# A change to a kernel

A Trainium2 kernel in raw Bass. Each change is traced through the code before it is run; then its result is given, and at the end why.

## The inputs

From the reference program:

~~~python
D_MODEL = 1024
BATCH = 1
SEQ = 2048
DEPTH = 1
HEAD_DIM = 64
DIFF_V_DIM = 2 * HEAD_DIM
DIFF_HEADS = D_MODEL // (2 * DIFF_V_DIM)
SB_HEAD_DIM = HEAD_DIM
SB_HEADS = D_MODEL // (2 * SB_HEAD_DIM)
MIX_WIDTH = DIFF_HEADS * DIFF_V_DIM + SB_HEADS * SB_HEAD_DIM
DIFF_QK = DIFF_HEADS * 2 * HEAD_DIM
DIFF_V = DIFF_HEADS * DIFF_V_DIM
SB_QKV = SB_HEADS * SB_HEAD_DIM
IN_COLS = 2 * DIFF_QK + DIFF_V + 3 * SB_QKV
ROPE_DIM = HEAD_DIM // 4
ROPE_THETA = 500000.0
D_FF = ((8 * D_MODEL // 3 + 255) // 256) * 256
Q_BLOCK = 128
NORM_EPS = 1e-5
kernel_name = "hybrid_diffattn_stickbreaking_swiglu"
_drawn_inputs = setup_inputs
def setup_inputs(seed: int = 0) -> dict:
    key = jax.random.key(seed)
    ks = jax.random.split(key, 18)
    f32 = jnp.float32
    def nrm(k, shape, scale):
        return jax.random.normal(k, shape, f32) * scale
    def gain(k, shape):
        return 1.0 + 0.02 * jax.random.normal(k, shape, f32)
    x = jax.random.normal(ks[0], (BATCH, SEQ, D_MODEL), f32)
    offset = jax.random.randint(ks[1], (BATCH, 1), 0, 1024, dtype=jnp.int32)
    positions = offset + jnp.arange(SEQ, dtype=jnp.int32)[None, :]
    return {
        "x": x,
        "positions": positions,
        "norm_attn_g": gain(ks[2], (DEPTH, D_MODEL)),
        "w_in": nrm(ks[3], (DEPTH, D_MODEL, IN_COLS), D_MODEL ** -0.5),
        "lambda_q1": nrm(ks[4], (DEPTH, HEAD_DIM), 0.1),
        "lambda_k1": nrm(ks[5], (DEPTH, HEAD_DIM), 0.1),
        "lambda_q2": nrm(ks[6], (DEPTH, HEAD_DIM), 0.1),
        "lambda_k2": nrm(ks[7], (DEPTH, HEAD_DIM), 0.1),
        "diff_subln_g": gain(ks[8], (DEPTH, DIFF_V_DIM)),
        "sb_norm_g": gain(ks[9], (DEPTH, SB_HEAD_DIM)),
        "w_out": nrm(ks[10], (DEPTH, MIX_WIDTH, D_MODEL), MIX_WIDTH ** -0.5),
        "norm_ffn_g": gain(ks[11], (DEPTH, D_MODEL)),
        "w_gate": nrm(ks[12], (DEPTH, D_MODEL, D_FF), D_MODEL ** -0.5),
        "w_up": nrm(ks[13], (DEPTH, D_MODEL, D_FF), D_MODEL ** -0.5),
        "w_down": nrm(ks[14], (DEPTH, D_FF, D_MODEL), D_FF ** -0.5),
        "final_norm_g": gain(ks[15], (D_MODEL,)),
    }
def setup_inputs(seed=0):
    import zlib
    import numpy as np
    out = dict(_drawn_inputs(seed))
    spreads = {}
    factors = {'lambda_k1': 3.969,
     'lambda_q2': 4.241,
     'diff_subln_g': 5.965,
     'sb_norm_g': 4.571,
     'norm_ffn_g': 4.836,
     'final_norm_g': 2.862}
    for name, (base, spread) in spreads.items():
        noise = np.random.default_rng([zlib.crc32(name.encode()), seed]).standard_normal(out[name].shape)
        drawn = base * np.exp(spread * noise) if base else spread * noise
        out[name] = __import__('jax').numpy.asarray(drawn.astype(out[name].dtype))
    for name, factor in factors.items():
        out[name] = (out[name] * factor).astype(out[name].dtype)
    return out
~~~

## The kernel

This version passes the check below. Parts that the changes do not touch are left out, as marked.

~~~python
import math
from contextlib import ExitStack
import numpy as np
import concourse.bass as bass
from concourse import mybir
F32 = mybir.dt.float32
F32R = mybir.dt.float32r
BF16 = mybir.dt.bfloat16
I32 = mybir.dt.int32
ALU = mybir.AluOpType
ACT = mybir.ActivationFunctionType
AX = mybir.AxisListType
ds = bass.ds
P = 128
# ... lines 15 to 22 left out
BLK = 512
# ... lines 24 to 56 left out
def add_parts(pool, sums_dram, sums_stored, n, tiles, part_of):
    lane, op, group = n % 2, n // 2 % SUM_OPS, n // (2 * SUM_OPS)
    f, done = 2 * group + lane, SUM_OPS * group + op
    if f >= tiles:
# ... lines 61 to 71 left out
def phase_project(nc, D, sums_dram, sums_stored, ident, ident_bf, causal, strict, qk_scratch, v_scratch, H, first_free):
    ctx = ExitStack()
    with ctx:
# ... lines 75 to 140 left out
        block = ctx.enter_context(nc.Block())
        @block.sync
        def _(sp):
# ... lines 144 to 176 left out
            sp.dma_start(raw_causal[:, 1, :], D["strict"]).then_inc(causal_loaded, 16)
# ... lines 178 to 231 left out
        @block.gpsimd
        def _(pool):
# ... lines 234 to 249 left out
            pool.tensor_copy(strict[:], raw_causal[:, 1, :]).then_inc(masks_cast, 1)
# ... lines 251 to 258 left out
            for cols in (slice(0, SEQ // 2), slice(SEQ // 2, SEQ)):
                cos, sin = cosT[:, cols], sinT[:, cols]
                chain(pool.tensor_copy(cos, cos.bitcast(I32)))
                chain(pool.tensor_scalar(cos, cos, invf[:, 0:1], 1.0, ALU.mult, ALU.mult))
                for table, quarter in ((sin, 0.0), (cos, 0.25)):
                    chain(pool.tensor_scalar(turns[:], cos, 1.0 / (2 * math.pi), quarter, ALU.mult, ALU.add))
                    chain(pool.tensor_scalar(turns[:], turns[:], MAGIC, -MAGIC, ALU.add, ALU.add))
                    chain(pool.tensor_scalar(part[:], turns[:], -TWO_PI[0], 1.0, ALU.mult, ALU.mult))
                    chain(pool.tensor_tensor(table, cos, part[:], ALU.add))
                    chain(pool.tensor_scalar(part[:], turns[:], -TWO_PI[1], 1.0, ALU.mult, ALU.mult))
                    chain(pool.tensor_tensor(table, table, part[:], ALU.add))
                    chain(pool.tensor_scalar(part[:], turns[:], -TWO_PI[2], quarter * 2 * math.pi,
                                             ALU.mult, ALU.add))
# ... lines 272 to 275 left out
        @block.scalar
# ... lines 277 to 385 left out
        @block.vector
        def _(dve):
            def variance(g):
                own = slice(2 * g, 2 * g + 2)
                dve.wait_ge(squared, 2 * g + 2)
                dve.tensor_scalar(var[:, own], sumsq[:, own], 1.0 / D_MODEL, EPS, ALU.mult, ALU.add).then_inc(var_ready, 1)
            def scale_row(t):
# ... lines 393 to 396 left out
                dve.scalar_tensor_tensor(out=row, in0=row, scalar=rstd[:, t:t + 1], in1=g_row[:], op0=ALU.mult,
                                         op1=ALU.mult).then_inc(scaled, 1)
# ... lines 399 to 407 left out
            def plain_lo(o):
# ... lines 409 to 411 left out
                dve.scalar_tensor_tensor(out=out_lo[:, b, :], in0=bank[o % BLOCKS][:], scalar=SCALE if kind_of(n) == "sq" else 1.0,
                                         in1=out_hi[:, b, :].bitcast(F32), op0=ALU.mult, op1=ALU.subtract).then_inc(unit_done, 1)
            def rotated_lo(o):
# ... lines 415 to 417 left out
                slot = (slice(None), b % 2, slice(None))
                dve.wait_ge(raw_copied, rot + 1)
                dve.tensor_tensor(turned_qk[slot], raw_qk[slot], cos, ALU.mult).then_inc(dve_chain, 1)
                dve.wait_ge(swapped[b % 2], 32 * (rot // 2 + 1))
                link(dve, dve_chain, rot * 2 + 2, dve.tensor_tensor(swapped_qk[slot], swapped_qk[slot], sin, ALU.mult))
                dve.tensor_tensor(turned_qk[slot], turned_qk[slot], swapped_qk[slot], ALU.add).then_inc(summed, 1)
# ... lines 424 to 426 left out
                dve.tensor_tensor(out_lo[:, b, :], turned_qk[slot], out_hi[:, b, :].bitcast(F32), ALU.subtract).then_inc(unit_done, 1)
# ... lines 428 to 477 left out
        @block.tensor
# ... lines 479 to 532 left out
CHUNK = 1024
CHUNK_TILES = CHUNK // P
PAIRS_OF_MAPS = 8
DIFF_PAIRS = 4
# ... lines 537 to 541 left out
def place_of(banks, tile):
    return next((b, tiles.index(tile)) for b, tiles in enumerate(banks) if tile in tiles)
def runs_of(tiles):
    cuts = [0] + [n for n in range(1, len(tiles)) if tiles[n] != tiles[n - 1] + 1] + [len(tiles)]
    return [(a, tiles[a], b - a) for a, b in zip(cuts, cuts[1:])]
def segments(big, small, c):
    if c == 0:
        return [dict(tile=big, key_tile=big + 1 - CHUNK_TILES, tiles=CHUNK_TILES, at=0, two=big >= CHUNK_TILES,
                     opens=True, closes=big < CHUNK_TILES)]
    rest = big + 1 - CHUNK_TILES
    found = [dict(tile=big, key_tile=0, tiles=rest, at=0, two=True, opens=False, closes=True)]
    if small is not None:
        found.append(dict(tile=small, key_tile=0, tiles=small + 1, at=rest, two=False, opens=True, closes=True))
    return found
def cols_of(seg):
    return slice(seg["at"] * P, (seg["at"] + seg["tiles"]) * P)
# ... lines 558 to 569 left out
def rows_of(p):
    rows = (p % DIFF_PAIRS) * COLS
    return (2 * GROUP + rows, 3 * GROUP + rows, rows) if p < DIFF_PAIRS else (rows, GROUP + rows, rows)
# ... lines 573 to 585 left out
def load_values(sp, v, v_scratch, p, done, above=0):
    first = rows_of(p)[2]
    sp.dma_start(v[:], v_scratch[p // DIFF_PAIRS, 1 - above:SEQ + 1 - above, first:first + COLS].rearrange("(k p) n -> p k n", p=P))\
      .then_inc(done, 16)
def score_matmuls(pe, z, query, k, m, segs, mask=None):
    for bank in range(2):
        for seg in segs:
            a, b = max(seg["at"], 4 * bank), min(seg["at"] + seg["tiles"], 4 * bank + 4)
# ... lines 594 to 602 left out
def attention_programs(nc, ctx, qk_scratch, v_scratch, lambdas_dram, g_mix_dram, g_mix, ident, ident_bf, causal, strict,
                    mix_scratch, H, F, ffn_inputs):
    memory = ExitStack()
    with memory:
        sb = lambda n, s, d=F32: memory.enter_context(nc.sbuf_tensor(n, s, d))
# ... lines 608 to 614 left out
        work = [sb(f"h_work{k}", [P, CHUNK]) for k in range(4)]
        more = sb("h_more", [P, 6 * CHUNK + P])
        attn_t = [sb(f"h_attn_t{u}", [P, CHUNK]) for u in range(2)]
# ... lines 618 to 628 left out
        total, inverse, factor = (sb(f"h_{n}", [P, 4]) for n in ("total", "inverse", "factor"))
        neg_lam = sb("h_neglam", [P, 1])
        lambdas, lam_prod = squares[:, 0:4, :], squares[:, 4:6, :]
        lam_dot, lam_exp = sb("h_lamdot", [P, 2]), sb("h_lamexp", [P, 2])
        sb("h_pad", [P, (-nc.sbuf_base % LINE) // 4])
        attn_t += [sb(f"h_attn_t{u}", [P, CHUNK]) for u in (2, 3)]
        lifted = [sb(f"h_lifted{s}", [P, GROUP]) for s in range(2)]
        v_step = [sb("h_vstep0", [P, TOK_TILES, COLS])]
        assert nc.sbuf_base <= H["free"]
        probs = [[w[:] for w in work], [more[:, k * CHUNK:(k + 1) * CHUNK] for k in range(4)]]
        behind_probs = 4 * CHUNK + P
        attn = [more[:, behind_probs + u * CHUNK:behind_probs + (u + 1) * CHUNK] for u in range(2)]
        masked = more[:, 0:CHUNK]
        gated = [more[:, k * CHUNK:(k + 1) * CHUNK] for k in (2, 3)]
        v_step.append(more[:, behind_probs:behind_probs + TOK_TILES * COLS].rearrange("p (t n) -> p t n", n=COLS))
        ring = [memory.enter_context(nc.psum_tensor(f"h_z{s}", [P, CHUNK], F32)) for s in range(3)]
        o_bank = [memory.enter_context(nc.psum_tensor(f"h_o{s}", [P, GROUP], F32)) for s in range(2)]
        outer, inner = H["outer"], H["inner"]
        stored = [sem(f"h_stored{s}") for s in range(2)]
        names = ["scored", "maxed", "exped", "shifted", "weighed", "scaled", "combined",
                 "transposed", "evacuated", "applied", "lambda_loaded", "lambda_ready", "lambda_chain", "g_loaded",
                 "squared", "pool_chain", "normed", "least", "summed", "inverted"]
        D = {n: sem(f"h_d_{n}") for n in names}
        names = ["scored", "gated", "scanned", "transposed", "stepped", "evacuated", "applied", "zero_ready",
                 "lifted", "laid", "summed", "norm_chain", "normed", "g_ready"]
        S = {n: sem(f"h_s_{n}") for n in names}
        o_copied = sem("h_o_copied")
        rounds, stats = [], [0, 0, 0]
        for p in range(DIFF_PAIRS):
            for r, (big, small) in enumerate(ROUNDS):
                two = big >= CHUNK_TILES
                rounds.append(dict(p=p, r=r, big=big, small=small, two=two, n=len(rounds), set=len(rounds) % 2,
                                   first_step=stats[0], first_unit=stats[1], twos=stats[2], steps=4 if two else 2,
                                   units=2 if two else 1))
                stats = [stats[0] + (4 if two else 2), stats[1] + (2 if two else 1), stats[2] + two]
        diff_steps, diff_units = stats[0], stats[1]
        units_through = lambda p: sum(R["units"] for R in rounds if R["p"] <= p)
        def step(R, k):
            m, c = divmod(k, 2) if R["two"] else (k, 0)
            return dict(m=m, c=c, g=R["first_step"] + k, z=k % 2, segs=segments(R["big"], R["small"], c))
        def unit(R, u):
            a = R["first_unit"] + u
            return dict(a=a, buf=a % 2, segs=segments(R["big"], R["small"], u), maps=(u, 2 + u) if R["two"] else (0, 1))
        last_unit = {R["first_unit"] + R["units"] - 1: R for R in rounds}
        owner = {R["first_unit"] + u: (R, u) for R in rounds for u in range(R["units"])}
        def query_of(s):
            return lambda m, part, tile: q_last[s][:, m, part, :] if tile == TOK_TILES - 1 \
                else q_main[s][:, m, part, tile * P:(tile + 1) * P]
        def stat(seg, m, c):
            return 2 * m + c if seg["two"] else 4 + m
        sticks, pieces = [], []
        for p in range(DIFF_PAIRS, PAIRS_OF_MAPS):
            for r, (big, small) in enumerate(ROUNDS):
                for c in range(2 if big >= CHUNK_TILES else 1):
                    i = len(pieces)
                    segs = segments(big, small, c)
                    closes = {(2, 1): 0, (4, 1): 1, (6, 1): 2, (8, 0): 3}.get((r, c))
                    pieces.append(dict(p=p, r=r, c=c, i=i, segs=segs, steps=(2 * i, 2 * i + 1), closes=closes,
                                       use=None if closes is None else 4 * p + closes))
                    sticks += [dict(m=m, e=2 * i + m, z=m, slot=(2 * i + m) % 4, buf=2 * ((i + 1) % 2) + m, segs=segs)
                               for m in range(2)]
        pieces_through = lambda p: sum(1 for t in pieces if t["p"] <= p)
        piece_at = lambda i: pieces[i] if 0 <= i < len(pieces) else None
        closing_at = lambda i: pieces[i] if 0 <= i < len(pieces) and pieces[i]["closes"] is not None else None
        closed_by = lambda use: use - 4 * DIFF_PAIRS
        scores_in, turned_in, held_by, place = {}, {}, [None, None, None], 0
# ... lines 695 to 710 stand in the diff
            def between(i):
# ... lines 712 to 729 stand in the diff
                load_queries(sp, q_last[s], qk_scratch, p, LAST_TILE, SEQ, 0, late_keys[s])
                load_keys(sp, k_st[s], qk_scratch, p, HALF_SEQ, SEQ, late_keys[s])
                load_keys(sp, k_st[s], qk_scratch, p, 0, HALF_SEQ, early_keys[s])
                load_queries(sp, q_main[s], qk_scratch, p, INNER[1], LAST_TILE, INNER[1], outer[s])
                load_queries(sp, q_main[s], qk_scratch, p, 0, INNER[0], 0, outer[s])
                load_values(sp, v_sb[s], v_scratch, p, values[s])
                if p >= DIFF_PAIRS:
                    load_values(sp, v_step[s], v_scratch, p, values[s], above=1)
                load_queries(sp, q_main[s], qk_scratch, p, INNER[0], INNER[1], INNER[0], inner[s])
            def store(p):
                if p < DIFF_PAIRS:
                    sp.wait_ge(D["normed"], 4 * (p + 1))
                else:
                    sp.wait_ge(S["normed"], 4 * (p - DIFF_PAIRS + 1))
                sp.dma_start(mix_scratch[:, p * COLS:(p + 1) * COLS].rearrange("(t p) n -> p t n", p=P), heads_out[p % 2][:])\
                  .then_inc(stored[p % 2], 16)
            sp.dma_start(lambdas[:], lambdas_dram).then_inc(D["lambda_loaded"], 16)
            sp.dma_start(g_mix[:], g_mix_dram).then_inc(D["g_loaded"], 16)
            load(1)
            sp.wait_ge(D["pool_chain"], 2)
            sp.dma_start(v_scratch[1, 0, :].rearrange("(p n) -> p n", p=P), no_value[:]).then_inc(H["v_stored"][0], 16)
            for p in range(PAIRS_OF_MAPS):
                if p < DIFF_PAIRS:
                    sp.wait_ge(D["applied"], units_through(p))
                else:
                    sp.wait_ge(S["applied"], pieces_through(p))
                if p + 2 == DIFF_PAIRS:
                    for i in range(2):
                        sp.wait_ge(H["v_stored"][i], 16 * (TOK_TILES + 1 - i))
                if p + 2 < PAIRS_OF_MAPS:
                    load(p + 2)
                elif p == PAIRS_OF_MAPS - 2:
                    load_ahead(sp, F, *ffn_inputs)
                else:
                    ahead()
                store(p)
                if p == PAIRS_OF_MAPS - 2:
                    sp.wait_ge(stored[0], 16 * (PAIRS_OF_MAPS // 2))
                    sp.wait_ge(stored[1], 16 * (PAIRS_OF_MAPS // 2 - 1))
                    sp.dma_start(F["natural"][:, :, 0:MIX_AHEAD], by_block(mix_scratch)[0][:, :, 0:MIX_AHEAD])\
                      .then_inc(F["mix_loaded"], 16)
            behind()
            sp.wait_ge(stored[1], 16 * (PAIRS_OF_MAPS // 2))
        def tensor(pe, ahead, last_lay=False):
            def scores(R, k):
                t, s, use = step(R, k), R["p"] % 2, R["p"] // 2 + 1
                if R["r"] == 0 and k == 0:
                    pe.wait_ge(late_keys[s], 96 * use)
                if R["r"] == 0 and k == 1:
                    pe.wait_ge(early_keys[s], 32 * use)
                if R["r"] == 1 and k == 0:
                    pe.wait_ge(outer[s], 128 * use)
                if R["r"] == 5 and k == 0:
                    pe.wait_ge(inner[s], 64 * use)
                if t["g"] >= 2:
                    pe.wait_ge(D["exped"], t["g"] - 1)
                score_matmuls(pe, ring[t["z"]], query_of(s), k_st[s], t["m"], t["segs"], (ident_bf, causal))\
                    .then_inc(D["scored"], 1)
            def turn(R, u):
                t = unit(R, u)
                pe.wait_ge(D["combined"], t["a"] + 1)
                pe.wait_ge(D["evacuated"], t["a"])
                for j in range(CHUNK_TILES):
                    mm = pe.transpose(ring[2][:, j * P:(j + 1) * P], attn[t["buf"]][:, j * P:(j + 1) * P], ident[:])
                mm.then_inc(D["transposed"], 1)
            def apply(R, u):
# ... lines 796 to 799 left out
                for seg in t["segs"]:
# ... lines 801 to 804 left out
                    for j in range(seg["tiles"]):
                        n = seg["at"] + j
                        mm = pe.matmul(o_bank[use % 2][:, at * COLS:(at + 1) * COLS],
                                       attn_t[t["buf"]][:, n * P:(n + 1) * P], v_sb[s][:, seg["key_tile"] + j, :],
                                       start=(seg["opens"] and j == 0),
                                       stop=(seg["closes"] and j == seg["tiles"] - 1))
                mm.then_inc(D["applied"], 1)
            def diff(j, breaking):
                R, u = owner.get(j, (None, 0))
                if R is not None:
                    scores(R, 2 * u)
                if j - LAG in owner:
                    turn(*owner[j - LAG])
                if R is not None:
                    scores(R, 2 * u + 1)
                if j - TAIL in owner:
                    apply(*owner[j - TAIL])
                breaking()
            def stick_scores(t, m):
# ... lines 824 to 832 left out
                slot, holder = scores_in[e]
# ... lines 834 to 837 left out
                score_matmuls(pe, ring[slot], query_of(s), k_st[s], m, t["segs"]).then_inc(S["scored"], 1)
            def stick_turn(step):
                e = step["e"]
                slot, holder = turned_in[e]
                pe.wait_ge(S["scanned"], e + 1)
                if holder is None:
                    pe.wait_ge(D["evacuated"], diff_units)
                else:
                    pe.wait_ge(S[holder[0]], holder[1])
                for j in range(CHUNK_TILES):
                    mm = pe.transpose(ring[slot][:, j * P:(j + 1) * P], work[step["slot"]][:, j * P:(j + 1) * P], ident[:])
                mm.then_inc(S["transposed"], 1)
            def stick_apply(t):
                s = t["p"] % 2
                if t["r"] == 0 and t["c"] == 0:
                    pe.wait_ge(S["stepped"], 4 * (t["p"] - DIFF_PAIRS + 1))
                pe.wait_ge(S["evacuated"], t["steps"][1] + 1)
                for seg in t["segs"]:
                    b, at = place_of(DIFF_BANKS, seg["tile"])
                    use = 4 * t["p"] + b
                    for j in range(seg["tiles"]):
# ... lines 859 to 861 left out
                        for m in range(2):
                            own = slice(m * HEAD_DIM, (m + 1) * HEAD_DIM)
                            mm = pe.matmul(o_bank[use % 2][own, at * P:(at + 1) * P], v_step[s][:, seg["key_tile"] + j, own],
                                           attn_t[sticks[t["steps"][m]]["buf"]][:, n * P:(n + 1) * P],
                                           start=(seg["opens"] and j == 0),
                                           stop=(seg["closes"] and j == seg["tiles"] - 1))
# ... lines 868 to 875 left out
            def breaking(i):
# ... lines 877 to 880 left out
                for m in range(2):
                    if turning is not None:
                        stick_turn(sticks[turning["steps"][m]])
                    if turning is pieces[-1] and m == 0:
# ... lines 885 to 890 left out
            if last_lay:
                lay(pieces[-1])
                return
            schedule(diff, breaking)
        def scalar(act, ahead, behind, last_settle=False):
            def exponential(R, k):
                t = step(R, k)
                act.wait_ge(D["maxed"], t["g"] + 1)
                if k < 2 and R["n"] >= 2:
                    before = rounds[R["n"] - 2]
                    act.wait_ge(D["combined"], before["first_unit"] + min(k + 1, before["units"]))
# ... lines 902 to 907 left out
            def evacuate(R, u):
# ... lines 909 to 912 left out
                act.activation(attn_t[t["buf"]][:], ring[2][:], ACT.Copy).then_inc(D["evacuated"], 1)
            def copy_bank(use, out, at, tiles, dim, p):
# ... lines 915 to 917 left out
                for first, tile, n in runs_of(tiles):
                    done = act.activation(out[:, tile:tile + n, at:at + dim], held[:, first:first + n, :], ACT.Copy)
                done.then_inc(o_copied, 1)
            def diff(j, breaking):
                ended = last_unit.get(j - 1)
                if ended is not None and ended["two"]:
                    act.wait_ge(D["shifted"], ended["twos"] + 1)
                    act.activation(weight[:], shift[:], ACT.Exp).then_inc(D["weighed"], 1)
                R, u = owner.get(j, (None, 0))
                if R is not None:
                    exponential(R, 2 * u)
                if j - LAG in owner:
                    evacuate(*owner[j - LAG])
                if R is not None:
                    exponential(R, 2 * u + 1)
                if j == 0:
                    act.wait_ge(D["lambda_ready"], 1)
                    act.activation(lam_exp[:], lam_dot[:], ACT.Exp).then_inc(D["lambda_ready"], 1)
                breaking()
                done = last_unit.get(j - TAIL)
                if done is not None and done["r"] in (2, 4, 6, 8):
                    act.wait_ge(D["applied"], j - TAIL + 1)
                    b = done["r"] // 2 - 1
                    copy_bank(4 * done["p"] + b, heads_out[done["p"] % 2], 0, DIFF_BANKS[b], COLS, done["p"])
# ... lines 942 to 948 left out
            def stick_evacuate(step):
                e = step["e"]
                act.wait_ge(S["transposed"], e + 1)
                if e == 0:
                    act.wait_ge(S["zero_ready"], 2)
                if e >= 4:
                    act.wait_ge(S["applied"], e // 2 - 1)
                elif e >= 2:
                    act.wait_ge(D["applied"], diff_units)
                act.activation(attn_t[step["buf"]][:], ring[turned_in[e][0]][:], ACT.Identity, bias=minus_one[:]).then_inc(S["evacuated"], 1)
# ... lines 959 to 985 left out
            if last_settle:
                settle(pieces[-1])
                return
            def after(now):
                if now == last_breaking:
                    ahead()
                if now == last_breaking + 3:
                    behind()
                for p in range(DIFF_PAIRS):
                    for tile in range(TOK_TILES):
                        if square_time(p, tile) != now:
                            continue
                        if tile == 0:
                            act.wait_ge(o_copied, 4 * (p + 1))
                        if p:
                            act.wait_ge(D["normed"], 4 * (p - 1) + tile // 4 + 1)
                        if TOK_TILES * p + tile >= 2:
                            act.wait_ge(D["squared"], TOK_TILES * p + tile - 1)
                        act.activation(junk[:, tile % 2, :], heads_out[p % 2][:, tile, :], ACT.Square, accum_out=sumsq[:, tile:tile + 1])\
                           .then_inc(D["squared"], 1)
            act.preload_act_table_set("natural_log_exp_and_others")
            schedule(diff, breaking, after)
            lift(pieces[-1])
        def vector(dve, ahead):
# ... lines 1010 to 1017 left out
                                             negate=True)
                done.then_inc(D["maxed"], 1)
            def lowest(R):
                least = neg_max[R["set"]]
                dve.wait_ge(D["maxed"], R["first_step"] + 4)
                dve.tensor_tensor(neg_all[:], least[:, 0:4:2], least[:, 1:4:2], ALU.min).then_inc(D["least"], 1)
            def invert(R):
                sums = both[R["set"]]
                if R["n"]:
                    dve.wait_ge(D["combined"], R["first_unit"])
                if R["two"]:
                    dve.wait_ge(D["summed"], R["twos"] + 1)
                    used = slice(0, 4 if R["small"] is not None else 2)
                else:
                    dve.wait_ge(D["exped"], R["first_step"] + R["steps"])
                    used = slice(2, 4)
                dve.reciprocal(inverse[:, used], sums[:, used]).then_inc(D["inverted"], 1)
            def combine(R, u):
                t = unit(R, u)
                one, other = t["maps"]
                dve.wait_ge(D["scaled"], t["a"] + 1)
                if t["a"] >= 2:
                    dve.wait_ge(D["transposed"], t["a"] - 1)
                for seg in t["segs"]:
                    cols = cols_of(seg)
                    by = factor[:, one:one + 1] if seg["two"] else inverse[:, 2:3]
                    done = dve.scalar_tensor_tensor(out=attn[t["buf"]][:, cols], in0=probs[R["set"]][one][:, cols], scalar=by,
                                                    in1=probs[R["set"]][other][:, cols], op0=ALU.mult, op1=ALU.add)
                done.then_inc(D["combined"], 1)
            def lambda_dots():
                pairs = lambdas[:].rearrange("p (m s) d -> p m s d", s=2)
                dve.wait_ge(D["lambda_loaded"], 16)
                link(dve, D["lambda_chain"], 1, dve.tensor_tensor(lam_prod[:], pairs[:, :, 0, :], pairs[:, :, 1, :], ALU.mult))
                dve.tensor_reduce(lam_dot[:], lam_prod[:], AX.X, ALU.add).then_inc(D["lambda_ready"], 1)
            def lambda_value():
                dve.wait_ge(D["lambda_ready"], 2)
                link(dve, D["lambda_chain"], 2,
                     dve.tensor_tensor(lam_dot[:, 0:1], lam_exp[:, 1:2], lam_exp[:, 0:1], ALU.subtract))
                link(dve, D["lambda_chain"], 3, dve.tensor_scalar(neg_lam[:], lam_dot[:, 0:1], -LAMBDA_INIT, None, ALU.add))
            def diff(j, breaking):
                if j == 1:
                    lambda_value()
                R, u = owner.get(j, (None, 0))
                ended = last_unit.get(j - 1)
                if R is not None:
                    maximum(R, 2 * u)
                if ended is not None and ended["two"]:
                    invert(ended)
                if R is not None:
                    maximum(R, 2 * u + 1)
                if j == 0:
                    lambda_dots()
                if j in last_unit and last_unit[j]["two"]:
                    lowest(last_unit[j])
                before, v = owner.get(j - 2, (None, 0))
                if before is not None and (v or not before["two"]):
                    combine(before, v)
                if ended is not None and ended["two"]:
                    combine(ended, 0)
                elif ended is not None:
                    invert(ended)
                breaking()
            def scan(e, t):
                m, held = e % 2, work[sticks[e]["slot"]]
                dve.wait_ge(S["gated"], e + 1)
                if e >= 4:
                    dve.wait_ge(S["transposed"], e - 3)
                for seg in t["segs"]:
                    begin, least = 1.0, zero[:].to_broadcast([P, seg["tiles"] * P])
                    if seg["opens"]:
                        least = masked[:, CHUNK - seg["tiles"] * P:]
                    if not seg["opens"]:
                        begin = work[sticks[e - 2]["slot"]][:, 0:1]
                        dve.wait_ge(S["scanned"], e - 1)
                    done = dve.tensor_tensor_scan(held[:, cols_of(seg)][:, ::-1], gated[m][:, cols_of(seg)][:, ::-1],
                                                  least[:, ::-1], begin, ALU.mult, ALU.max)
                done.then_inc(S["scanned"], 1)
            def sum_squares(t):
                dve.wait_ge(o_copied, t["use"] + 1)
                if closed_by(t["use"]):
                    dve.wait_ge(S["normed"], closed_by(t["use"]))
                dve.tensor_reduce(s_sumsq[:], squares[:], AX.X, ALU.add).then_inc(S["summed"], 1)
            def breaking(i):
                cur, closed = piece_at(i), closing_at(i - 5)
                if i == 0:
                    dve.memset(minus_one[:], -1.0).then_inc(S["zero_ready"], 1)
                    dve.memset(zero[:], 0.0).then_inc(S["zero_ready"], 1)
                    dve.wait_ge(D["combined"], diff_units)
                    dve.memset(masked[:, 0:CHUNK - P], 0.0).then_inc(S["zero_ready"], 1)
                    dve.tensor_scalar(masked[:, CHUNK - P:], strict[:], -1.0, -1.0, ALU.max, ALU.mult).then_inc(S["zero_ready"], 1)
                    dve.wait_ge(S["zero_ready"], 4)
                if cur is not None:
                    for e in cur["steps"]:
                        scan(e, cur)
                if closed is not None:
                    sum_squares(closed)
            def after(now):
                if now == last_breaking:
                    ahead()
            schedule(diff, breaking, after)
            return lambda: sum_squares(pieces[-1])
        def gpsimd(pool, another_sum):
            links = [0]
            def chain(instruction):
                links[0] += 1
                link(pool, D["pool_chain"], links[0], instruction)
            by_map = lambda t: t.rearrange("p (m c) -> p m c", c=2)
            wide = lambda t: t.unsqueeze(2).to_broadcast([P, 2, 2])
            def shifts(R):
                pool.wait_ge(D["least"], R["twos"] + 1)
                pool.tensor_tensor(by_map(shift[:]), wide(neg_all[:]), by_map(neg_max[R["set"]][:, 0:4]), ALU.subtract)\
                    .then_inc(D["shifted"], 1)
            def totals(R):
                pool.wait_ge(D["exped"], R["first_step"] + R["steps"])
                pool.wait_ge(D["weighed"], R["twos"] + 1)
                chain(pool.tensor_tensor(total[:], row_sum[R["set"]][:], weight[:], ALU.mult))
                pool.tensor_tensor(both[R["set"]][:, 0:2], total[:, 0:4:2], total[:, 1:4:2], ALU.add)\
                    .then_inc(D["summed"], 1)
            def factors(R):
                pool.wait_ge(D["inverted"], R["n"] + 1)
                if R["two"]:
                    chain(pool.tensor_tensor(by_map(factor[:]), by_map(weight[:]), wide(inverse[:, 0:2]), ALU.mult))
            def scale(R, u):
                t = unit(R, u)
                other = t["maps"][1]
                for seg in t["segs"]:
                    part = probs[R["set"]][other][:, cols_of(seg)]
                    by = factor[:, other:other + 1] if seg["two"] else inverse[:, 3:4]
                    done = pool.tensor_scalar(part, part, by, neg_lam[:, 0:1], ALU.mult, ALU.mult)
                done.then_inc(D["scaled"], 1)
            def diff(j, breaking):
                ended = last_unit.get(j - 1)
                if ended is not None:
                    if ended["two"]:
                        totals(ended)
                    factors(ended)
                    for u in range(ended["units"]):
                        scale(ended, u)
                if j in last_unit and last_unit[j]["two"]:
                    shifts(last_unit[j])
                breaking()
            def normalize(p, quarter):
                own = slice(4 * quarter, 4 * quarter + 4)
                part = heads_out[p % 2][:, own, :]
                pool.wait_ge(D["squared"], TOK_TILES * p + 4 * quarter + 4)
                chain(pool.tensor_scalar(var[:, own], sumsq[:, own], 1.0 / COLS, EPS, ALU.mult, ALU.add))
                chain(pool.tensor_tensor(rstd[:, own], var[:, own], exponent[:, own], ALU.pow))
                pool.tensor_tensor(part, part, rstd[:, own].unsqueeze(2).to_broadcast([P, 4, COLS]), ALU.mult)\
                    .then_inc(D["normed"], 1)
            def step_values(p, part):
                s, own = p % 2, slice(4 * part, 4 * part + 4)
                if part == 0:
                    pool.wait_ge(values[s], 16 * DIFF_PAIRS // 2 + 32 * (p // 2 - DIFF_PAIRS // 2 + 1))
                pool.tensor_tensor(v_step[s][:, own, :], v_step[s][:, own, :], v_sb[s][:, own, :], ALU.subtract).then_inc(S["stepped"], 1)
            def normalize_bank(t):
                closed = closed_by(t["use"])
                pool.wait_ge(S["summed"], closed + 1)
                link(pool, S["norm_chain"], 2 * closed + 1,
                     pool.tensor_scalar(s_var[:], s_sumsq[:], 1.0 / HEAD_DIM, EPS, ALU.mult, ALU.add))
                link(pool, S["norm_chain"], 2 * closed + 2,
                     pool.tensor_tensor(s_rstd[:], s_var[:], exponent[:, 0:HEADS], ALU.pow))
                for first, tile, n in runs_of(DIFF_BANKS[t["closes"]]):
                    own = heads_out[t["p"] % 2][:, tile:tile + n, :].rearrange("p t (m d) -> p (t m) d", d=HEAD_DIM)
                    by = s_rstd[:, 2 * first:2 * (first + n)].unsqueeze(2).to_broadcast([P, 2 * n, HEAD_DIM])
                    done = pool.tensor_tensor(own, own, by, ALU.mult)
# ... lines 1183 to 1187 left out
            def after(now):
                if 0 < now <= SUMS_ALL - SUMS_EARLY:
                    another_sum(now - 1)
                for p in range(DIFF_PAIRS):
                    for quarter in range(4):
                        if norm_time(p, quarter) == now:
                            normalize(p, quarter)
                for p in range(DIFF_PAIRS, PAIRS_OF_MAPS):
                    for part in range(4):
                        if now == (stepped_at(p) if p == DIFF_PAIRS else stepped_at(p) + part):
                            step_values(p, part)
                if now == diff_units + TAIL:
                    pool.wait_ge(D["g_loaded"], 16)
                    pool.tensor_scalar(g_mix[:, 0:DIFF_PAIRS], g_mix[:, 0:DIFF_PAIRS], 1.0 - LAMBDA_INIT, 1.0, ALU.mult, ALU.mult)\
                        .then_inc(S["g_ready"], 1)
            chain(pool.memset(exponent[:], -0.5))
            chain(pool.memset(no_value[:], 0.0))
            schedule(diff, breaking, after)
            normalize_bank(pieces[-1])
        return dict(sync=sync, tensor=tensor, scalar=scalar, vector=vector, gpsimd=gpsimd, o_copied=o_copied, last_heads=heads_out[1],
                    normed=S["normed"], banks=4 * DIFF_PAIRS, uses=4 * PAIRS_OF_MAPS, scanned=S["scanned"], steps=len(sticks), g_ready=S["g_ready"])
# ... lines 1209 to 1214 left out
STAGES = 3
# ... lines 1216 to 1219 left out
PAIRS_OF_BLOCKS = BLOCKS // 2
RUN = FT // 2
# ... lines 1222 to 1266 left out
def pieces_through(g):
    return 16 * (g // PIECES + 1)
# ... lines 1269 to 1278 left out
def ahead_buffers(nc, ctx, H, low):
# ... lines 1280 to 1289 left out
    pieces = stage + STAGES * row
    fourth_x = pieces + STAGES * half
# ... lines 1292 to 1324 left out
    F["piece"] = [at(f"piece{s}", [P, BLK], pieces + half * s if s < 3 else others + 2 * half) for s in range(PIECES)]
# ... lines 1326 to 1344 left out
def ffn_programs(nc, ctx, F, A, x, mix_scratch, w_stream, sums_dram, sums_stored, down_sums, down_stored, act_dram, combined,
# ... lines 1346 to 1348 left out
    with memory:
# ... lines 1350 to 1366 left out
        S = {n: sem(f"f_{n}") for n in names}
# ... lines 1368 to 1401 left out
        def sync(sp):
# ... lines 1403 to 1426 left out
            def store_act(b, f):
                sp.wait_ge(S["act_made"], FT * b + f + 1)
                for cell in (act_dram[b, f], combined[b // 2, twin_cell(b, f), f % RUN]):
                    sp.dma_start(cell, act_out[f % 2][:]).then_inc(act_stored[f % 2], 16)
            def load_piece(q, n):
# ... lines 1432 to 1442 left out
                cell = {"a11": act_dram[2 * q, r], "a12": act_dram[2 * q, RUN + r], "a22": act_dram[2 * q + 1, RUN + r],
                        "s3": combined[q, 0, r], "s2": combined[q, 1, r], "s1": combined[q, 2, r], "s4": combined[q, 3, r]}[name]
# ... lines 1445 to 1502 left out
        def gpsimd(pool):
# ... lines 1504 to 1540 left out
            def combine_acts(q):
                odd = act_dram[2 * q + 1]
                s3, s2, s1, s4 = (combined[q, i] for i in range(4))
# ... lines 1544 to 1586 left out
        def scalar(act, first_turns=False, last_settle=None):
            squares, junk_use = [0, 0], [None]
            def square(which, b, half, tiles):
                for t in tiles:
# ... lines 1591 to 1623 left out
            def stage(q, n):
                g = stage_of(q, n)
                act.wait_ge(pieces_loaded[g % PIECES], pieces_through(g))
# ... lines 1627 to 1747 left out
        def vector(dve, last_sum):
# ... lines 1749 to 1754 left out
            def place(q, odd, half, t):
                return x_sum[2 * q + odd][:, t, half * HALF:(half + 1) * HALF]
            def add_product(q, p, t):
# ... lines 1758 to 1763 left out
                for odd, half, sign in into:
                    held = place(q, odd, half, t)
                    done = dve.tensor_tensor(held, held, made, ALU.add if sign > 0 else ALU.subtract)
                done.then_inc(S["x2_half"] if DOWN[p] in ("a12", "s2", "s4") else S["cleared"], 1)
            def norm_tiles(b, scale):
# ... lines 1769 to 1771 left out
                def spread(t):
                    col = slice(t, t + 1)
                    dve.wait_ge(S["squared2"], last * 2 * TPB + TPB + t + 1)
                    dve.scalar_tensor_tensor(out=var[1][:, col], in0=sums_of(1, b)[:, 1, col], scalar=1.0 / D_MODEL,
                                             in1=first_half[:, col], op0=ALU.mult, op1=ALU.add).then_inc(S["var2"], 1)
# ... lines 1777 to 1781 left out
                link(dve, S["summed"], sums[0],
                     dve.tensor_scalar(first_half[:], sums_of(1, b)[:, 0, :], 1.0 / D_MODEL, EPS, ALU.mult, ALU.add))
# ... lines 1784 to 1796 left out
            def variance(which, b):
# ... lines 1798 to 1801 left out
                dve.tensor_scalar(var[which][:], var[which][:], 1.0 / D_MODEL, EPS, ALU.mult, ALU.add)\
                   .then_inc(S[f"var{which + 1}"], 1)
            def scale_in(b, t):
# ... lines 1805 to 1808 left out
                dve.tensor_scalar(natural[:, t, :], x_sum[b][:, t, :], rstd[0][:, t:t + 1], None, ALU.mult)\
                   .then_inc(S["scaled"], 1)
            def scale_out(b, t):
                held = x_sum[b][:, t, :]
                dve.wait_ge(S["consts"], 32)
                dve.scalar_tensor_tensor(out=held, in0=held, scalar=rstd[1][:, t:t + 1], in1=g_final[:], op0=ALU.mult,
                                         op1=ALU.mult).then_inc(S["final"], 1)
            def scale_tiles(which, b, tiles):
                dve.wait_ge(S[f"powered{which + 1}"], (FINISHED.index(b) if which else b) + 1)
                for t in tiles:
                    (scale_out if which else scale_in)(b, t)
            def mix_lo(b, chunks):
                for k in chunks:
                    dve.wait_ge(S["mix_hi"], b * KC + k + 1)
                    dve.scalar_tensor_tensor(out=turned_lo[turned_of(b)][:, k, :], in0=bank[mix_bank(b, k)][:], scalar=g_mix[:, k:k + 1],
                                             in1=turned_hi[turned_of(b)][:, k, :].bitcast(F32), op0=ALU.mult,
                                             op1=ALU.subtract).then_inc(S["mix_lo"], 1)
            def dve_plain(b, chunks):
                for k in chunks:
                    dve.wait_ge(S["h2_turned"], b * KC + k + 1)
                    dve.tensor_scalar(natural[:, :, k * P:(k + 1) * P], bank[H2_BANK[b] + k % 4][:].rearrange("p (t q) -> p t q", q=P),
                                      g_ffn[:, k:k + 1], None, ALU.mult).then_inc(S["dve_plain"], 1)
# ... lines 1831 to 1869 left out
            def product(tile, slot, earlier, minus):
                if earlier is not None:
                    dve.wait_ge(act_stored[slot], earlier)
                dve.wait_ge(S["silued"], tile + 1)
                dve.wait_ge(S["added"], tile * 7 + 7)
                dve.scalar_tensor_tensor(out=act_out[slot][:], in0=gated[:], scalar=-1.0 if minus else 1.0, in1=up[:],
                                         op0=ALU.mult, op1=ALU.mult).then_inc(S["act_made"], 1)
# ... lines 1877 to 2231 left out
def build_program(nc, D, out):
# ... lines 2233 to 2236 left out
    with ctx:
        sb = lambda n, s, d=F32: ctx.enter_context(nc.sbuf_tensor(n, s, d))
        ident = sb("ident_sb", [P, P])
        ident_bf, causal, strict = (sb(n, [P, P], BF16) for n in ("ident_bf", "causal", "strict"))
# ... lines 2241 to 2246 left out
        phase_project(nc, D, sums_dram, sums_stored, ident, ident_bf, causal, strict, qk_scratch, v_scratch, H, first_free)
        assert nc.sbuf_base == first_free
        F = ahead_buffers(nc, ctx, H, first_free)
        A = attention_programs(nc, ctx, qk_scratch, v_scratch, D["lambdas"].partition_broadcast(P), D["g_mix"], g_mix, ident,
                               ident_bf, causal, strict, mix_scratch, H, F,
# ... lines 2252 to 2255 left out
        combined = nc.dram_tensor("combined_acts", [PAIRS_OF_BLOCKS, 4, RUN, P, BLK], F32).ap()
        down_stored = [ctx.enter_context(nc.semaphore(f"down_stored{i}")) for i in range(2)]
        M = ffn_programs(nc, ctx, F, A, D["x"], mix_scratch, D["w_stream"], sums_dram,
                         [(done, 16 * SUMS_ALL // 2) for done in sums_stored], down_sums, down_stored, act_dram, combined,
                         D["g_final"][0].partition_broadcast(P), g_mix, ident, out)
        block = ctx.enter_context(nc.Block())
        @block.sync
# ... lines 2263 to 2265 left out
        @block.gpsimd
# ... lines 2267 to 2269 left out
        @block.scalar
# ... lines 2271 to 2273 left out
        @block.vector
# ... lines 2275 to 2277 left out
        @block.tensor
# ... lines 2279 to 2281 left out
def host_arrays(x, positions, norm_attn_g, w_in, lambda_q1, lambda_k1, lambda_q2, lambda_k2, diff_subln_g,
# ... lines 2283 to 2300 left out
    return dict(
        x=x[0], positions=positions, g_attn=norm_attn_g, w_qk=w_qk, w_v=w_v, w_stream=w_stream,
        lambdas=np.concatenate([lambda_q1, lambda_k1, lambda_q2, lambda_k2]),
        g_mix=np.concatenate([np.tile(diff_subln_g[0], DIFF_PAIRS), np.tile(sb_norm_g[0], HEADS)]).reshape(KC, P).T,
# ... lines 2305 to 2307 left out
        strict=np.where(col >= row, -1e30, 0.0).astype(np.float32))
# ... lines 2309 to 2318 left out
~~~

## The check

Each version is built for the chip and then run in the instruction-level simulator with its race detector on. The run must end, and the outputs must be finite and agree with the reference within bounds. A version can fail by a data race, a semaphore race, a deadlock, NaN or inf, wrong values, a read of memory that it has not written, or a refusal by the build. The simulator fills memory that was never written with NaN and refuses most reads of bytes that still belong to an earlier tile.

## Change 1, to the kernel above

~~~diff
--- before.py
+++ after.py
@@ -695,16 +695,16 @@
         for i in range(len(pieces) + 2):
             for m in range(2):
                 if i < len(pieces):
-                    slot = m if i < 2 else place % 3
+                    slot = m if i < 3 else place % 3
                     scores_in[2 * i + m], held_by[slot] = (slot, held_by[slot]), ("gated", 2 * i + m + 1)
-                    place += i >= 2
+                    place += i >= 3
             for m in range(2):
                 if 0 <= i - 2:
-                    slot = place % 3 if i <= len(pieces) else 2
+                    slot = m if i < 3 else place % 3 if i <= len(pieces) else 2
                     turned_in[2 * (i - 2) + m], held_by[slot] = (slot, held_by[slot]), ("evacuated", 2 * (i - 2) + m + 1)
-                    place += 1
+                    place += i >= 3
         def stepped_at(p):
-            return diff_units + pieces_through(p - 1) - 6 if p > DIFF_PAIRS else diff_units
+            return diff_units + pieces_through(p - 1) - 7 if p > DIFF_PAIRS else diff_units
         LAG = 4
         TAIL = LAG + 1
         def schedule(diff, breaking, after=lambda now: None):
@@ -712,18 +712,18 @@
                 if i >= 0:
                     breaking(i)
             for j in range(diff_units + TAIL):
-                diff(j, lambda: between(j - diff_units - 1))
+                diff(j, lambda: between(j - diff_units))
                 after(j)
-            for i in range(TAIL - 1, len(pieces) + 3):
+            for i in range(TAIL, len(pieces) + 3):
                 between(i)
-                after(diff_units + 1 + i)
+                after(diff_units + i)
         def ends(p):
             return units_through(p) - 1 + TAIL
         def square_time(p, tile):
             return ends(p) + 1 + tile
         def norm_time(p, quarter):
             return square_time(p, 4 * quarter + 3) + 1
-        last_breaking = diff_units + len(pieces)
+        last_breaking = diff_units + len(pieces) - 1
         def sync(sp, ahead, behind):
             def load(p):
                 s = p % 2
~~~

### Trace

1. The diff, hunk by hunk.
 - `slot = m if i < 3 else place % 3` and `place += i >= 3`: the score slots of `ring` (PSUM) for stick pieces 0 to 2, recorded in `scores_in` and `held_by`.
 - `slot = m if i < 3 else ...` and `place += i >= 3` in the second loop: the transpose slots `turned_in` for piece 0.
 - `stepped_at`: -6 becomes -7, the time of `step_values` on gpsimd (`v_step`, `S["stepped"]`).
 - `between(j - diff_units)`: `breaking(0)` moves from j = diff_units + 1 to j = diff_units on every engine that calls `schedule`.
 - The second loop starts at `TAIL`, with `after(diff_units + i)`.
 - `last_breaking` drops by 1, which times `ahead()` and `behind()`.

2. Sizes. The closing keys `(2, 1)`, `(4, 1)`, `(6, 1)`, `(8, 0)` are met where the piece has c = 1 for r = 2, 4, 6 and c = 0 for r = 8. Sixteen query tiles with `CHUNK_TILES` = 8 give eight rounds with `two` and one single round, so 17 units per pair and diff_units = 68 over four pairs. `ROUNDS` itself is left out; the later steps use du = diff_units and say where the shape of the last round matters.

3. Does every index i still get exactly one `between`? The first loop has j from 0 to du + 4, so i runs to 4, and negative i is dropped by `if i >= 0`. The second loop runs 5 to len(pieces) + 2. Before, it was 0 to 3 and then 4 onward. `after` covers 0 to du + 4, then du + 5 onward. No gap and no repeat; this closes.

4. Ring slots. New i = 0: scores of steps 0, 1 on slots 0, 1. i = 1: steps 2, 3 on 0, 1. i = 2: steps 4, 5 on 0, 1 (holders gated 3, 4), then turns of steps 0, 1 on slots 0, 1 with holders gated 5 and gated 6. i = 3: place 0, scores on 0 and 1 (holders evacuated 1, 2), turn of step 2 on slot 2 with holder None, turn of step 3 on slot 0 with holder gated 7. For holder None, `pe.wait_ge(D["evacuated"], diff_units)` covers the diff transposes, which use `ring[2]`. The last diff turn is at j = du + 3 (`j - LAG` = du - 1), and `diff` on the tensor engine issues it before `breaking()`, which is i = 3 there. So slot 2 is first taken by a stick turn in the same j, after the last diff turn, and the wait can be met. That suits the shift.

5. Do the turns at i = 2 wait on something behind them? Turn of step 0 waits for gated 5 and turn of step 1 for gated 6. Whether the scalar engine gates a step before it evacuates the turn with the same m is in lines 959 to 985, which are left out. No verdict from here.

6. Now the vector engine, which also runs `schedule(diff, breaking, after)`. Its `breaking(0)` contains `dve.wait_ge(D["combined"], diff_units)` before the two writes to `masked`, because `masked = more[:, 0:CHUNK]` is `probs[1][0]`. Question: are all du increments of `D["combined"]` ahead of that wait, now that it sits at j = du? The only printed increment is `done.then_inc(D["combined"], 1)` in `combine`, one per unit, on the vector engine itself.

7. Where `combine` is called in `diff(j, breaking)`: first `before, v = owner.get(j - 2, ...)` with `if before is not None and (v or not before["two"]): combine(before, v)`; second `if ended is not None and ended["two"]: combine(ended, 0)` with `ended = last_unit.get(j - 1)`. For a two-unit round with units a and a + 1, j = a + 2 combines unit a (second call) and j = a + 3 combines unit a + 1 (first call). For a single unit a, j = a + 2 combines it. A first trip: round 0 has units 0 and 1; unit 0 is combined at j = 2, unit 1 at j = 3.

8. The last trips, with du = 68. Unit 67 is the last unit of the last round. If that round is single, it goes by the first call at j - 2 = 67, so j = 69. If it were a two-unit round, unit 67 has v = 1 and again goes at j = 69. Both readings of the left-out `ROUNDS` give j = du + 1.

9. At j = 68 the queue holds: `owner.get(68)` is None, so no `maximum`; `owner.get(66)` is unit 66, the second unit of the two-unit round before, so `combine` of unit 66; `ended` is the single round 35, so `invert(ended)`; then `breaking()`, now `between(68 - 68)`, which is `breaking(0)`. By then units 0 to 66 are combined, giving 67 increments. The wait asks for 68. The 68th stands in `diff(69)`, behind the wait on the same queue.

10. Could the later instruction pass the wait? The Trainium skill's PSUM page states that the VectorE queue is strict FIFO, and each engine has its own instruction stream, so a `combine` behind a wait cannot run before it. Before the change, `breaking(0)` was in j = 69, after `combine` of unit 67 in the same call, and the wait was met at 68.

11. Could another engine supply the missing increment? The printed scalar line `act.wait_ge(D["combined"], ...)` and the tensor line `pe.wait_ge(D["combined"], t["a"] + 1)` are waits. `scale` on gpsimd increments `D["scaled"]`. The tensor engine's turn of unit 67 needs combined 68, at j = 71, so it stops also; the pool's `scale(ended, u)` for unit 67 at j = 68 does not help the count. None supplies it.

12. Remaining places. `stepped_at(p)` - 7 keeps its distance to the pieces, which all moved by one. `last_breaking` = du + len(pieces) - 1 is the moved image of the old value. For p = `DIFF_PAIRS`, `stepped_at` stays du, the `after(du)` that follows `breaking(0)`; its waits are on loads of `values[s]`, not on a stick count. These raise nothing that could be met sooner.

13. Weighing. The vector engine stops at j = du on a count of du where only du - 1 increments can precede it, on every schedule. The order at i = 2 remains undecided but lies behind this point. Everything downstream (masked, scans, turn of the last unit, stores) waits on it. The forecast is a hang.

Verdict before the run: it deadlocks (chance of passing: 3 in 100).

### Result

The version deadlocked.

~~~text
DeadlockException: Deadlock detected!
simulate(): machine quiescent with 36 timeline(s) still parked — deadlock:
  core 0 I-14094: parked on SemWait { wait: SyncWait { sync_type: semaphore, id: 183, ant_name: Some("h_d_combined"), wait_mode: sem_ge_imm, wait_value: Some(68), wait_reg: None }, receive_overhead_ns: 7 }
  core 0 I-20748: parked on SemWait { wait: SyncWait { sync_type: semaphore, id: 198, ant_name: Some("h_s_gated"), wait_mode: sem_ge_imm, wait_value: Some(3), wait_reg: None }, receive_overhead_ns: 29 }
  core 0 I-4982: parked on SemWait { wait: SyncWait { sync_type: semaphore, id: 193, ant_name: Some("h_d_normed"), wait_mode: sem_ge_imm, wait_value: Some(12), wait_reg: None }, receive_overhead_ns: 0 }
[cut]
~~~

## Trying a fix

Step 9 found the fault: `h_d_combined` is parked at 68, `diff_units`, because the last unit's `combine` follows `breaking(0)`. This repair puts that one combine ahead of the moved wait and skips its old call; relaxing the wait would expose probabilities in `more`.

~~~diff
--- before.py
+++ after.py
@@ -1071,5 +1071,5 @@
                     lowest(last_unit[j])
                 before, v = owner.get(j - 2, (None, 0))
-                if before is not None and (v or not before["two"]):
+                if before is not None and (v or not before["two"]) and j != diff_units + 1:
                     combine(before, v)
                 if ended is not None and ended["two"]:
@@ -1077,4 +1077,6 @@
                 elif ended is not None:
                     invert(ended)
+                    if j == diff_units:
+                        combine(ended, 0)
                 breaking()
             def scan(e, t):
~~~

At j = 68 the single last round is inverted, scaled by the pool and combined before the stick wait, giving exactly 68 increments. The combine also needs 66 transposes; unit 65's turn follows stick piece 0's scores, and its 65 evacuations precede the scalar engine's `breaking(0)`. No cycle is visible. The main risk is a left-out wait, or the now earlier stick evacuation of step 2 waiting on the last diff apply, which follows `breaking(3)`. Chance of passing: 76 in 100.

The patched version passed the check.

The pass confirms that unit 67's `combine` can run at j = 68 and that the left-out waits close no cycle in the simulated run. The patch cures the fault: the wait for 68 and all hunks of the change stay. On the vector queue `breaking(0)` again stands directly behind that `combine`, as it did before the change, since the vector engine's `diff(69)` held nothing else; the shift remains in the order of the other engines' queues. No hunk was tested alone, and the patched version was not run on a chip.

## Why change 1 failed

The rule comes from the code's order and the Trainium skill's PSUM page, which calls the VectorE queue strict FIFO: an increment behind a wait on its own queue cannot meet that wait. Before the change, `breaking(0)` came at j = 69, behind the `combine` of unit 67 in the same call. A chip would hang too; that is not run.

The trace in hindsight. The forecast of a hang was right. Steps 7 to 9 decided it and hold; step 10 supplied the queue rule. Step 11's "at j=71, so it stops also" names a stop that was likely not reached: in step 4's table step 4's scores, in `breaking(2)` at j = 70, hold slot 0 under gated 3, and the message shows a wait on gated 3. Steps 2 and 9 inferred the rounds from left-out `ROUNDS`; the printed 68 confirms the unit count. Step 5's doubt is answered by the passing run only so far: the turns at i = 2 close no cycle there. The order of gating and evacuation stays in lines 959 to 985, which are not printed.

To carry over. When part of a software-pipelined schedule is moved earlier, take each wait in the moved part whose count needs the same engine's own increments, and check that the last one it needs is issued before the wait on that in-order queue.
